# A change to a kernel

A Trainium2 kernel in raw Bass. Each change is traced through the code before it is run; then its result is given, and at the end why.

## The inputs

From the reference program:

~~~python
D_MODEL = 1024
BATCH = 1
SEQ = 256
DEPTH = 1
DEC_BATCH = 1
DEC_SEQ = 1024
PAST_LEN = 128
D_MIX = D_MODEL
POOL_WIDTH = D_MIX // 2
POOL_WINDOWS = (2, 4, 8, 16)
POOL_GROUP = POOL_WIDTH // len(POOL_WINDOWS)
MLSTM_WIDTH = D_MIX - POOL_WIDTH
MLSTM_HEADS = 4
MLSTM_HEAD_DIM = MLSTM_WIDTH // MLSTM_HEADS
CHUNK = 128
N_GATE_COLS = 4 * MLSTM_HEADS
OFF_POOL = 0
OFF_Q = OFF_POOL + POOL_WIDTH
OFF_K = OFF_Q + MLSTM_WIDTH
OFF_V = OFF_K + MLSTM_WIDTH
OFF_O = OFF_V + MLSTM_WIDTH
OFF_G = OFF_O + MLSTM_WIDTH
P_IN = OFF_G + N_GATE_COLS
N_GROUPS = 4
EXPERTS_PER_GROUP = 8
N_EXPERTS = N_GROUPS * EXPERTS_PER_GROUP
TOP_K_INNER = 2
D_EXPERT = D_MODEL // 2
MOE_BLOCK = 128
EPS = 1e-6
kernel_name = "hymba_pool_mlstm_hmoe_encoder"
_drawn_inputs = setup_inputs
def setup_inputs(seed: int = 0) -> dict:
    key = jax.random.key(seed)
    ks = jax.random.split(key, 20)
    f32 = jnp.float32
    nrm = lambda k, shape, s: jax.random.normal(k, shape, f32) * s
    H = MLSTM_HEADS
    i_bias = nrm(ks[6], (DEPTH, 2 * H), 0.1)
    f_bias = jnp.tile(jnp.linspace(3.0, 6.0, H, dtype=f32), 2)[None, :] + nrm(ks[7], (DEPTH, 2 * H), 0.1)
    return {
        "x_prompt": nrm(ks[0], (BATCH, SEQ, D_MODEL), 1.0),
        "x_sample": nrm(ks[1], (DEC_BATCH, DEC_SEQ, D_MODEL), 1.0),
        "norm1_g": 1.0 + nrm(ks[2], (DEPTH, D_MODEL), 0.05),
        "w_in": nrm(ks[3], (DEPTH, D_MODEL, P_IN), D_MODEL ** -0.5),
        "pool_w": nrm(ks[4], (DEPTH, len(POOL_WINDOWS), POOL_GROUP, POOL_GROUP), POOL_GROUP ** -0.5),
        "pool_scale": 1.0 + nrm(ks[5], (DEPTH, POOL_WIDTH), 0.1),
        "gate_b": jnp.concatenate([i_bias, f_bias], axis=-1),
        "head_norm_g": 1.0 + nrm(ks[8], (DEPTH, MLSTM_WIDTH), 0.05),
        "w_out": nrm(ks[9], (DEPTH, D_MIX, D_MODEL), D_MIX ** -0.5),
        "norm2_g": 1.0 + nrm(ks[10], (DEPTH, D_MODEL), 0.05),
        "router_group_w": nrm(ks[11], (DEPTH, D_MODEL, N_GROUPS), D_MODEL ** -0.5),
        "router_group_b": nrm(ks[12], (DEPTH, N_GROUPS), 0.01),
        "router_expert_w": nrm(ks[13], (DEPTH, D_MODEL, N_GROUPS, EXPERTS_PER_GROUP), D_MODEL ** -0.5),
        "router_expert_b": nrm(ks[14], (DEPTH, N_GROUPS, EXPERTS_PER_GROUP), 0.01),
        "expert_w_gate": nrm(ks[15], (DEPTH, N_EXPERTS, D_MODEL, D_EXPERT), D_MODEL ** -0.5),
        "expert_w_up": nrm(ks[16], (DEPTH, N_EXPERTS, D_MODEL, D_EXPERT), D_MODEL ** -0.5),
        "expert_w_down": nrm(ks[17], (DEPTH, N_EXPERTS, D_EXPERT, D_MODEL), D_EXPERT ** -0.5),
        "final_norm_g": 1.0 + nrm(ks[18], (D_MODEL,), 0.05),
    }
def setup_inputs(seed=0):
    import zlib
    import numpy as np
    out = dict(_drawn_inputs(seed))
    spreads = {}
    factors = {'router_group_b': 3.399, 'router_expert_b': 3.554}
    for name, (base, spread) in spreads.items():
        noise = np.random.default_rng([zlib.crc32(name.encode()), seed]).standard_normal(out[name].shape)
        drawn = base * np.exp(spread * noise) if base else spread * noise
        out[name] = __import__('jax').numpy.asarray(drawn.astype(out[name].dtype))
    for name, factor in factors.items():
        out[name] = (out[name] * factor).astype(out[name].dtype)
    return out
~~~

## The kernel

This version passes the check below. Parts that the changes do not touch are left out, as marked.

~~~python
from contextlib import ExitStack
import numpy as np
import concourse.bass as bass
from concourse import mybir
F32 = mybir.dt.float32
F32R = mybir.dt.float32r
BF16 = mybir.dt.bfloat16
I32 = mybir.dt.int32
ALU = mybir.AluOpType
ACT = mybir.ActivationFunctionType
AX = mybir.AxisListType
P = 128
KB = 1024
EPS = 1e-6
MASKED = -1e30
def build(nc, x_prompt, x_sample, norm1_g, w_in, pool_w, pool_scale, gate_b, head_norm_g, w_out,
# ... lines 17 to 20 left out
    T = S0 + S1
    NT = T // P
    C0 = S0 // P
    KD = D // P
    NG = pool_w.shape[1]
    WINDOWS = (2, 4, 8, 16)
    H = head_norm_g.shape[1] // P
    PW, MW = NG * P, H * P
    GR = router_group_w.shape[2]
    EPG = router_expert_w.shape[3]
    E = GR * EPG
    F = expert_w_gate.shape[3]
    KF = F // P
    NL = GR + E
    CAP = T
    SEGS = [(0, 512), (512, 512), (1024, 256)]
    assert (NT, KD, NG, H, KF, E) == (10, 8, 4, 4, 4, 32) and D == 1024
    xn2_dram = nc.dram_tensor("xn2_scratch", (T, D), F32).ap()
    y_dram = nc.dram_tensor("expert_rows", (2 * T + P, D), F32).ap()
    list_dram = nc.dram_tensor("row_lists", (E * CAP, 1), I32).ap()
    pooled_dram = nc.dram_tensor("pooledT", (PW, T), F32).ap()
    ogate_dram = nc.dram_tensor("ogateT", (MW, T), F32).ap()
# ... lines 43 to 48 left out
    def const(name, shape, dt=F32):
        size = int(np.prod(shape[1:])) * (2 if dt == BF16 else 4)
        off = top[0]
        top[0] += (size + 31) // 32 * 32
        return at(name, off, shape, dt)
    ident = const("ident", [P, P])
    identb = const("identb", [P, P], BF16)
    maskb = const("maskb", [P, 2, P], BF16)
    laterb = const("laterb", [P, P], BF16)
    onesb = const("onesb", [P, P], BF16)
    zero_row = const("zero_row", [64, P])
    edge = const("edge", [P, NG, 16])
    wpool = const("wpool", [P, NG, P])
    pscale = const("pscale", [P, NG])
    hgain = const("hgain", [P, H])
    gbias = const("gbias", [64, 2])
    rw = const("rw", [P, KD, NL])
    rbias = const("rbias", [P, NL])
    ramp_i = const("ramp_i", [P, EPG + E], I32)
    ramp = const("ramp", [P, EPG])
    ebase = const("ebase", [P, E])
    rowval = const("rowval", [P, 2, NT], I32)
    epsc = const("epsc", [P, 1])
    onec = const("onec", [P, 1])
    cols = const("cols", [P, NT, 3, 8])
    decay = const("decay", [P, 8, NT])
# ... lines 75 to 82 stand in the diff
    mlast = const("mlast", [64, NT])
    rgs = const("rgs", [P, NT, GR])
    rd21 = const("rd21", [P, NT])
    wts = const("wts", [P, 4, NT])
    chosen = const("chosen", [P, NT, E], BF16)
    half_steps = const("half_steps", [1, 4], I32)
    R0 = (top[0] + 63) // 64 * 64
    X0 = R0
    xT_hi = at("xT_hi", X0, [P, KD, T], F32R)
    xT_lo = at("xT_lo", X0 + 40 * KB, [P, KD, T], F32R)
# ... lines 93 to 97 left out
    qT = at("qT", Q0, [P, H, T], F32)
    kT = at("kT", Q0 + 20 * KB, [P, H, T], F32)
    v = at("v", Q0 + 40 * KB, [P, NT, H, P + 1], F32)
# ... lines 101 to 110 left out
    g_i, g_f, g_e, g_b, g_m = (at(n, A0 + 5 * KB * i, [64, T], F32)
                               for i, n in enumerate(("g_i", "g_f", "g_e", "g_b", "g_m")))
    V0 = Q0 + 40 * KB + 4 * NT * H * (P + 1)
# ... lines 114 to 118 left out
    state = at("state", X0 + 72 * KB, [P, 2, H, P + 1], F32)
# ... lines 120 to 137 left out
    og = at("og", X0 + 76 * KB, [P, 2, H, P], F32)
# ... lines 139 to 166 left out
    psum = nc.alloc_psum_tensor("psum", [P, 8, 512], F32)
# ... lines 168 to 170 left out
    with ctx:
        ctx.enter_context(nc.allow_non_contiguous_dma(reason="one word to a partition"))
        def sem(name):
            return ctx.enter_context(nc.semaphore(name))
        consts_in, g1_in, list_set = sem("consts_in"), sem("g1_in"), sem("list_set")
        x_load = [sem(f"x_load{i}") for i in range(3)]
        w_load = [sem(f"w_load{i}") for i in range(2)]
        ev_out = [sem(f"ev_out{i}") for i in range(4)]
        pool_step, consts_done, bias_zero, edges_done, gate_slot_zero = (
            sem(n) for n in ("pool_step", "consts_done", "bias_zero", "edges_done", "gate_slot_zero"))
        sq_done, root_done, xn_done, xt_ready, xhi_done, xlo_done = (
            sem(n) for n in ("sq_done", "root_done", "xn_done", "xt_ready", "xhi_done", "xlo_done"))
# ... lines 183 to 191 stand in the diff
        wohi_done, wolo_done = sem("wohi_done"), sem("wolo_done")
        c_in = [sem(f"c_in{i}") for i in range(2)]
        g2_in = sem("g2_in")
        xc_in = [sem(f"xc_in{i}") for i in range(2)]
        hsum_done, hss_done, hroot_done, hrecip_done, hn_done, hT_ready, mixf_done, mixhi_done, mixlo_done = (
            sem(n) for n in ("hsum_done", "hss_done", "hroot_done", "hrecip_done", "hn_done", "hT_ready", "mixf_done",
                             "mixhi_done", "mixlo_done"))
        out_ready, x1_done, x1root_done, xn2_done, xn2T_ready, xn2T_done, logits_ready, logits_taken = (
            sem(n) for n in ("out_ready", "x1_done", "x1root_done", "xn2_done", "xn2T_ready", "xn2T_done", "logits_ready",
# ... lines 201 to 220 left out
        U, G, O, K, Q, VV = 0, NG, NG + 1, NG + 1 + H, NG + 1 + 2 * H, NG + 1 + 3 * H
        NSL = VV + H
        COL = {U: 0, Q: PW, K: PW + MW, VV: PW + 2 * MW, O: PW + 3 * MW}
# ... lines 224 to 227 left out
        for first, count, kind in ((U, NG, "u"), (G, 1, "g"), (O, H, "o"), (K, H, "k"), (Q, H, "q")):
            for s in range(len(SEGS)):
                proj += [(kind, first + c, s) for c in range(count)]
                if kind == "o" and s < 2:
# ... lines 232 to 234 left out
        def act_results(n):
            return sum(kind in "ukq" for kind, _, _ in proj[:n])
# ... lines 237 to 249 left out
        for n, (kind, m, s) in enumerate(proj):
            if kind == "o":
# ... lines 252 to 286 left out
        def _(sp):
            def slice_in(m):
                if m >= 2:
                    sp.wait_ge(wlo_done, m - 1)
                if m == G:
                    sp.wait_ge(gate_slot_zero, 1)
                    for blk in range(4):
                        c = GATES + H * blk
                        sp.dma_start(w_st[:, m % 2, :, 32 * blk:32 * blk + H],
                                     w_in[0, :, c:c + H].rearrange("(p k) n -> p k n", k=KD)).then_inc(w_load[m % 2], 16)
# ... lines 297 to 303 left out
            for dst, src in (
# ... lines 305 to 309 left out
                (rbias[:, 0:GR], router_group_b[0:1, :].broadcast_to([P, GR])),
                (rbias[:, GR:NL], router_expert_b[0:1].rearrange("a g e -> a (g e)").broadcast_to([P, E])),
# ... lines 312 to 314 left out
            for d in range(2):
                for kind in range(2):
                    c = kind * 2 * H + d * H
                    sp.dma_start(gbias[32 * d:32 * d + H, kind:kind + 1],
                                 gate_b[0:1, c:c + H].rearrange("a h -> h a")).then_inc(consts_in, 16)
# ... lines 320 to 332 left out
            sp.dma_start(g2_b[:, :], norm2_g[0:1, :].broadcast_to([P, D])).then_inc(g2_in, 16)
# ... lines 334 to 371 left out
            last = 2 * n_half - 1
            for c in range(4):
                down_in(last_piece(last, c), last, c)
            sp.wait_ge(y_out, 32 * n_half)
            sp.dma_start(gf_b[:, :], final_norm_g.rearrange("(a d) -> a d", a=1).broadcast_to([P, D])).then_inc(gf_in, 16)
            for t in range(NT):
                for k in range(2):
                    sp.dma_start(f_y[:, t, k, :], y_dram[k * T + t * P:k * T + (t + 1) * P, :]).then_inc(f_in[t], 16)
# ... lines 380 to 384 left out
        def _(pool):
# ... lines 386 to 389 left out
            for t in range(3):
                x_in_tile(t)
                if t == 0:
                    pool.dma_start(g1_b[:, :], norm1_g[0:1, :].broadcast_to([P, D])).then_inc(g1_in, 16)
            pool.memset(gbias[:, :], 0.0).then_inc(bias_zero, 1)
            pool.memset(ident[:, :], 0.0).then_inc(pool_step, 1)
            pool.memset(epsc[:, :], EPS).then_inc(consts_done, 1)
            pool.memset(onec[:, :], 1.0).then_inc(consts_done, 1)
            pool.wait_ge(pool_step, 1)
            pool.affine_select(out=ident[:, :], in_=ident[:, :], compare_op=ALU.not_equal, fill=1.0, base=0,
                               pattern=[[-1, P]], channel_multiplier=1).then_inc(consts_done, 1)
            for t in range(3, NT):
                x_in_tile(t)
            pool.memset(zero_row[:, :], 0.0).then_inc(consts_done, 1)
            pool.memset(onesb[:, :], 1.0).then_inc(consts_done, 1)
# ... lines 405 to 408 left out
            pool.affine_select(out=identb[:, :], in_=identb[:, :], compare_op=ALU.not_equal, fill=1.0, base=0,
                               pattern=[[-1, P]], channel_multiplier=1).then_inc(consts_done, 1)
            for d, sign in enumerate((1, -1)):
                pool.affine_select(out=maskb[:, d, :], in_=maskb[:, d, :], compare_op=ALU.is_ge, fill=MASKED, base=0,
                                   pattern=[[sign, P]], channel_multiplier=-sign).then_inc(consts_done, 1)
            pool.affine_select(out=laterb[:, :], in_=laterb[:, :], compare_op=ALU.is_ge, fill=0.0, base=-1,
                               pattern=[[1, P]], channel_multiplier=-1).then_inc(consts_done, 1)
# ... lines 416 to 420 left out
            pool.iota(rowval[:, :, :], pattern=[[T, 2], [P, NT]], base=0, channel_multiplier=1).then_inc(consts_done, 1)
            pool.iota(sentinel[:, :], pattern=[[0, E * CAP // 80 // P], [1, P]], base=2 * T,
# ... lines 423 to 426 left out
            pool.tensor_copy(ramp[:, :], ramp_i[:, 0:EPG]).then_inc(consts_done, 1)
            pool.tensor_copy(ebase[:, :], ramp_i[:, EPG:EPG + E]).then_inc(consts_done, 1)
            pool.dma_start(list_dram.rearrange("(q n) a -> q (n a)", q=80), sentinel[:, :]).then_inc(list_set, 16)
            for i, (kind, c, s) in enumerate(ring):
                a, n = SEGS[s]
                dram = ogate_dram if kind == "o" else pooled_dram
# ... lines 433 to 435 left out
            for t in order:
                pool.wait_ge(h_done, complete_after(t))
                pool.tensor_tensor(h_fb[:, 0, t, :], h_fb[:, 0, t, :], h_fb[:, 1, t, :], ALU.add).then_inc(hsum_done, 1)
# ... lines 439 to 485 left out
                list_in(2 * j + 2, 0)
                rows_in(2 * j + 2, 0)
                rows_out(2 * j - 1, 1)
            rows_out(2 * n_half - 2, 0)
            rows_out(2 * n_half - 1, 1)
        @block.tensor
        def _(pe):
            def product3(out, a, b, start, stop):
                (a_hi, a_lo), (b_hi, b_lo) = a, b
# ... lines 495 to 502 stand in the diff
                    pe.wait_ge(xlo_done, t - 1)
                for k in range(KD):
                    last = pe.transpose(psum[:, 4 + 2 * (t % 2) + k // 4, (k % 4) * P:(k % 4 + 1) * P],
                                        xn[:, t % 2, k:D:KD], ident[:, :])
                last.then_inc(xt_ready, 1)
            pe.wait_ge(consts_done, 3)
            for t in range(4):
                x_transposes(t)
            def mix_pooled(g):
                pe.wait_ge(pooled, g + 1)
                for s in range(len(SEGS)):
# ... lines 514 to 519 left out
                    for col, seq, m in parts:
                        first = pos[seq] + a + col - (S0 if seq else 0)
                        last = pe.matmul(out[:, col:col + m], wpool[:, g, :], u_ext[:, g, first:first + m],
                                         start=True, stop=True)
                    last.then_inc(mixer_ready, 1)
            pe.wait_ge(consts_in, 16 * 11)
            for n, (kind, m, s) in enumerate(proj):
# ... lines 527 to 530 left out
                for k in range(KD):
                    last = product3(psum[:, n % 4, 0:length], (w_hi[:, m % 4, k, :], w_lo[:, m % 4, k, :]),
                                    (xT_hi[:, k, a:a + length], xT_lo[:, k, a:a + length]), k == 0, k == KD - 1)
                last.then_inc(proj_ready, 1)
                if n < NT - 4:
                    x_transposes(4 + n)
                for g in mixer_after.get(n, ()):
                    mix_pooled(g)
                if kind == "o" and n + 1 < NPROJ and proj[n + 1][0] == "k":
                    pe.wait_ge(ev_full, place["a", NG - 1, 2] + 1)
                    pe.wait_ge(rows_ready, 1)
                    for c in range(NT):
                        for kind, row in enumerate((g_m, g_i, g_b)):
                            o = (c % 3) * 108 + kind * 36
                            last = pe.transpose(psum[:, 4 + c // 3, o:o + 36], row[0:36, c * P:(c + 1) * P],
# ... lines 546 to 552 stand in the diff
                n = NPROJ + t
                if t == 0:
                    pe.wait_ge(wlo_done, NSL)
                bank_free(pe, n)
                for k in range(KD):
                    tok = slice(t * P, (t + 1) * P)
                    last = product3(psum[:, n % 4, :], (xT_hi[:, k, tok], xT_lo[:, k, tok]),
                                    (w_hi[:, :, k, :], w_lo[:, :, k, :]), k == 0, k == KD - 1)
                last.then_inc(proj_ready, 1)
            def unit_scores(n):
                step, pair, d, ck = unit(n)
                tok = slice(ck * P, (ck + 1) * P)
                heads = (2 * pair, 2 * pair + 1)
                if n >= 2:
                    pe.wait_ge(qi_done, n - 1)
                for hh_, h in enumerate(heads):
                    pe.transpose(psum[:, 4 * d, hh_ * P:(hh_ + 1) * P], kT[:, h, tok], ident[:, :])
                for hh_, h in enumerate(heads):
                    last = pe.matmul(psum[:, 4 * d, (2 + hh_) * P:(3 + hh_) * P], kT[:, h, tok], qT[:, h, tok],
                                     start=True, stop=True)
                last.then_inc(kq_ready, 1)
# ... lines 574 to 583 stand in the diff
                heads = (2 * pair, 2 * pair + 1)
                pe.wait_ge(qi_done, n + 1)
                if n >= 2:
                    pe.wait_ge(h_done, n - 1)
                    pe.wait_ge(state_done, n - 1)
                for hh_, h in enumerate(heads):
                    out = psum[:, 4 * d + 2, hh_ * (P + 1):(hh_ + 1) * (P + 1)]
                    pe.matmul(out, qi[:, d, hh_, :], state[:, d, h, :], start=True, stop=False)
                    last = pe.matmul(out, sT[:, d, hh_, :], v[:, ck, h, :], start=False, stop=True)
                if carries(step):
                    for hh_, h in enumerate(heads):
                        last = pe.matmul(psum[:, 4 * d + 3, hh_ * (P + 1):(hh_ + 1) * (P + 1)], uk[:, d, hh_, :],
                                         v[:, ck, h, :], start=True, stop=True)
                last.then_inc(kv_ready, 1)
            pe.wait_ge(v_took, NT)
            pe.wait_ge(v_ones, 1)
            pe.wait_ge(state_zero, 1)
            pe.wait_ge(cols_done, 1)
# ... lines 602 to 606 left out
            def h_transposes(i):
# ... lines 608 to 610 left out
                for k in range(H):
                    last = pe.transpose(psum[:, 4, k * P:(k + 1) * P], h_fb[:, 0, order[i], k * P:(k + 1) * P],
                                        ident[:, :])
                last.then_inc(hT_ready, 1)
            def out_rows(t, half):
# ... lines 616 to 619 left out
                for k in range(KD):
                    c = slice(half * 512, (half + 1) * 512)
                    last = product3(psum[:, 2 * (t % 2) + half, :], (mix_hi[:, t % 2, k, :], mix_lo[:, t % 2, k, :]),
                                    (wo_hi[:, k, c], wo_lo[:, k, c]), k == 0, k == KD - 1)
                if half == 1:
                    last.then_inc(out_ready, 1)
            def xn2_transposes(t):
# ... lines 627 to 629 left out
                for k in range(KD):
                    last = pe.transpose(psum[:, 5 + k // 4, (k % 4) * P:(k % 4 + 1) * P], xn2[:, t % 2, k:D:KD],
                                        ident[:, :])
                last.then_inc(xn2T_ready, 1)
            def router(t, ranks_read):
# ... lines 635 to 639 left out
                for k in range(KD):
                    last = pe.matmul(psum[:, 7, 0:NL], xn2T[:, k, :], rw[:, k, :], start=(k == 0), stop=(k == KD - 1))
                last.then_inc(logits_ready, 1)
# ... lines 643 to 650 left out
            pe.wait_ge(consts_done, N_CONST)
# ... lines 652 to 670 left out
            for t in range(NT):
                last = pe.matmul(psum[:, 7, 128:128 + E], onesb[:, :], chosen[:, t, :], start=(t == 0), stop=(t == NT - 1))
            last.then_inc(count_ready, 1)
            def ex_transposes(i, b):
                pe.wait_ge(gx_load[b], slot_loads(i, b))
                wait(pe, exlo_done, i)
                for k in range(KD):
                    last = pe.transpose(psum[:, 2 + k // 4, (k % 4) * P:(k % 4 + 1) * P], gx[:, b, k:D:KD], ident[:, :])
                last.then_inc(ext_ready, 1)
            def gate_up(i, b):
                pe.wait_ge(exlo_done, i + 1)
                wait(pe, h_ready, i)
                for c in range(8):
                    number, _, r, _ = gu_piece(i, c)
                    pe.wait_ge(elo_done, number + 1)
                    for kk in range(2):
                        k = 2 * (c // 2) + kk
                        last = product3(psum[:, c % 2, :], (ex_hi[:, b, k, :], ex_lo[:, b, k, :]),
                                        (e_hi[:, r, kk, :], e_lo[:, r, kk, :]), k == 0, k == KD - 1)
                    last.then_inc(piece_used, 1)
            def down(piece, i):
# ... lines 692 to 694 left out
                for c in range(4):
                    number, _, r, _ = piece(c)
                    pe.wait_ge(elo_done, number + 1)
                    for half in range(2):
                        last = product3(psum[:, 4 + half, :], (ht_hi[:, c, :], ht_lo[:, c, :]),
                                        (e_hi[:, r, half, :], e_lo[:, r, half, :]), c == 0, c == 3)
                    last.then_inc(piece_used, 1)
            def h_turn(i):
                pe.wait_ge(h_ready, i + 1)
                for k in range(KF):
                    last = pe.transpose(psum[:, 6, k * P:(k + 1) * P], hh[:, k:F:KF], ident[:, :])
                last.then_inc(ht_ready, 1)
# ... lines 707 to 723 left out
        def _(act):
            steps = [0]
            def link(ins):
                steps[0] += 1
                ins.then_inc(act_step, 1)
                act.wait_ge(act_step, steps[0])
            def w_part(m):
# ... lines 731 to 733 left out
                act.activation(w_hi[:, m % 4, :, :], w_st[:, m % 2, :, :], ACT.Copy).then_inc(whi_done, 1)
            def x_part(t):
                act.wait_ge(xt_ready, t + 1)
                b = 4 + 2 * (t % 2)
                for half in range(2):
                    ins = act.activation(xT_hi[:, 4 * half:4 * half + 4, t * P:(t + 1) * P],
                                         psum[:, b + half, :].rearrange("p (k n) -> p k n", k=4), ACT.Copy)
# ... lines 741 to 744 left out
            def take(n):
                kind, m, s = proj[n]
                a, length = SEGS[s]
                src = psum[:, n % 4, 0:length]
                if kind != "g":
                    act.wait_ge(proj_ready, n + 1)
                if kind == "u":
                    act.wait_ge(pads_zero, 1)
                    parts = [(0, pos[0], S0), (S0, pos[1], length - S0)] if s == 0 else [(0, pos[1] + a - S0, length)]
                    for col, first, w in parts:
                        ins = act.activation(u_ext[:, m, first:first + w], src[:, col:col + w], ACT.Copy)
                    ins.then_inc(act_took, 1)
                elif kind == "o":
                    i = place["o", m - O, s]
                    ring_slot(i)
                    act.activation(ev[:, i % 4, 0:length], src, ACT.Sigmoid).then_inc(ev_full, 1)
# ... lines 761 to 767 stand in the diff
                    act.activation(qT[:, m - Q, a:a + length], src, ACT.Copy).then_inc(act_took, 1)
                if s == len(SEGS) - 1 and m + 4 < NSL:
                    w_part(m + 4)
                if kind == "o" and m == O + 1 and s == 0:
                    act.wait_ge(g_abs, 1)
                    act.activation(g_e[:, :], g_e[:, :], ACT.Exp).then_inc(g_exp, 1)
                    act.wait_ge(g_exp, 1)
                    act.activation(g_e[:, :], g_e[:, :], ACT.Ln, bias=onec[0:64, :], scale=1.0).then_inc(g_ln, 1)
                for g in mixer_after.get(n, ()):
                    for s2 in range(len(SEGS)):
# ... lines 778 to 780 left out
                        act.activation(ev[:, i % 4, 0:SEGS[s2][1]], psum[:, 4 + (3 * g + s2) % 4, 0:SEGS[s2][1]],
                                       ACT.Copy, scale=pscale[:, g:g + 1]).then_inc(ev_full, 1)
            act.wait_ge(consts_done, 2)
# ... lines 784 to 800 left out
            act.wait_ge(turned, 1)
            act.wait_ge(dec_ready, 1)
            for b in range(4):
                cs = min(3, NT - 3 * b)
                for kind in range(3):
                    for d in range(2):
                        src = psum[:, 4 + b, 0:cs * 108].rearrange("p (c r) -> p c r", c=cs)
                        o = kind * 36 + 32 * d
                        act.activation(cols[:, 3 * b:3 * b + cs, kind, d * H:(d + 1) * H], src[:, :, o:o + H],
                                       ACT.Exp if kind else ACT.Copy)
            act.activation(decay[:, :, :], psum[:, 7, 256:256 + 2 * H * NT].rearrange("p (r c) -> p r c", r=2 * H),
                           ACT.Exp).then_inc(cols_done, 1)
            for t in range(NT):
                act.wait_ge(proj_ready, NPROJ + t + 1)
                src = psum[:, (NPROJ + t) % 4, :].rearrange("p (h n) -> p h n", h=H)
                if t == 0:
                    act.wait_ge(v_ones, 1)
                act.activation(v[:, t, 0:H - 1, 0:P], src[:, 1:H, :], ACT.Copy)
                act.activation(v[:, t, H - 1, 0:P], src[:, 0, :], ACT.Copy).then_inc(v_took, 1)
            for i in range(4):
                act.wait_ge(ev_out[i], 16 * len(ring[i::4]))
            act.wait_ge(cols_done, 1)
            def head_squares(i):
                t = order[i]
                act.wait_ge(hsum_done, i + 1)
                for h in range(H):
# ... lines 827 to 830 left out
            for n in range(NU):
# ... lines 832 to 838 left out
                for hh_ in range(2):
                    r = d * H + 2 * pair + hh_
                    ins = act.activation(uk[:, d, hh_, :], psum[:, 4 * d, hh_ * P:(hh_ + 1) * P], ACT.Copy,
# ... lines 842 to 846 left out
                for hh_ in range(2):
                    r = d * H + 2 * pair + hh_
                    ins = act.activation(wgt[:, d, hh_, :], psum[:, 4 * d + 1, hh_ * P:(hh_ + 1) * P], ACT.Exp,
                                         bias=cols[:, ck, 0, r:r + 1])
                ins.then_inc(wgt_done, 1)
                if n % 4 == 3 and step < KD:
                    i = step
                    act.wait_ge(wo_load[i % 2], 16 * (i // 2 + 1))
                    act.activation(wo_hi[:, i, :], w_st[:, i % 2, :, :].rearrange("p k n -> p (k n)"),
                                   ACT.Copy).then_inc(wohi_done, 1)
# ... lines 857 to 860 left out
            def norm_heads(i):
# ... lines 862 to 864 left out
                for h in range(H):
                    ins = act.activation(h_fb[:, 0, t, h * P:(h + 1) * P], h_fb[:, 0, t, h * P:(h + 1) * P], ACT.Copy,
                                         scale=hstat[:, 1, i, h:h + 1])
                ins.then_inc(hn_done, 1)
            def mix_hi_part(i):
# ... lines 870 to 872 left out
                act.activation(mix_hi[:, i % 2, :, :], mixf[:, i % 2, :, :], ACT.Copy).then_inc(mixhi_done, 1)
# ... lines 874 to 880 left out
            def xn2T_part(i):
# ... lines 882 to 884 left out
                for half in range(2):
                    ins = act.activation(xn2T[:, 4 * half:4 * half + 4, :],
                                         psum[:, 5 + half, :].rearrange("p (k n) -> p k n", k=4), ACT.Copy)
# ... lines 888 to 908 left out
            act.activation(rgs[:, :, :], rgs[:, :, :], ACT.Exp)
            act.activation(rd21[:, :], rd21[:, :], ACT.Exp).then_inc(wexp_done, 1)
            def hi_part(piece):
# ... lines 912 to 914 left out
                act.activation(e_hi[:, r, :, :], e_st[:, slot, :, :], ACT.Copy).then_inc(ehi_done, 1)
            def ex_hi_part(i, b):
                act.wait_ge(ext_ready, i + 1)
                for half in range(2):
                    ins = act.activation(ex_hi[:, b, 4 * half:4 * half + 4, :],
                                         psum[:, 2 + half, :].rearrange("p (k n) -> p k n", k=4), ACT.Copy)
                ins.then_inc(exhi_done, 1)
            def ht_hi_part(i):
                act.wait_ge(ht_ready, i + 1)
                act.activation(ht_hi[:, :, :], psum[:, 6, :].rearrange("p (k n) -> p k n", k=KF),
                               ACT.Copy).then_inc(hthi_done, 1)
            def y_half(i, b, whole):
                act.wait_ge(piece_used, whole)
                act.activation(yo[:, b, 0:512], psum[:, 4, :], ACT.Copy).then_inc(y_left, 1)
# ... lines 929 to 974 left out
        def _(dve):
            steps = [0]
            def link(ins):
                steps[0] += 1
                ins.then_inc(dve_step, 1)
                dve.wait_ge(dve_step, steps[0])
            def w_part(m):
                dve.wait_ge(whi_done, m + 1)
                dve.tensor_tensor(w_lo[:, m % 4, :, :], w_st[:, m % 2, :, :], w_hi[:, m % 4, :, :].bitcast(F32),
                                  ALU.subtract).then_inc(wlo_done, 1)
# ... lines 985 to 987 left out
            def x_part(t):
                dve.wait_ge(xhi_done, t + 1)
                b = 4 + 2 * (t % 2)
                for half in range(2):
                    k = slice(4 * half, 4 * half + 4)
                    ins = dve.tensor_tensor(xT_lo[:, k, t * P:(t + 1) * P],
                                            psum[:, b + half, :].rearrange("p (k n) -> p k n", k=4),
                                            xT_hi[:, k, t * P:(t + 1) * P].bitcast(F32), ALU.subtract)
# ... lines 996 to 1000 left out
            for t in range(NT):
# ... lines 1002 to 1005 left out
                dve.scalar_tensor_tensor(out=xn[:, t % 2, :], in0=x_in[:, t % 3, :], scalar=stat[:, 1, t:t + 1],
                                         in1=g1_b[:, :], op0=ALU.mult, op1=ALU.mult).then_inc(xn_done, 1)
# ... lines 1008 to 1012 left out
            def pool_group(g):
# ... lines 1014 to 1017 left out
                link(dve.tensor_tensor(ps_a[:, 1:PADW], src[:, 0:PADW - 1], src[:, 1:PADW], ALU.add))
                lo, hi, cur = 1, PADW, 0
                while 2 * r < w:
                    lo, hi = lo + r, hi - r
                    link(dve.tensor_tensor(bufs[1 - cur][:, lo:hi], bufs[cur][:, lo - r:hi - r],
                                           bufs[cur][:, lo + r:hi + r], ALU.add))
                    cur, r = 1 - cur, 2 * r
                sums = bufs[cur]
                for seq, length in enumerate((S0, S1)):
                    for c, e in ((pos[seq], 0), (pos[seq] + length - 8, 8)):
                        ins = dve.tensor_tensor(sums[:, c:c + 8], sums[:, c:c + 8], edge[:, g, e:e + 8], ALU.mult)
                link(ins)
                for seq, length in enumerate((S0, S1)):
                    a = pos[seq]
                    ins = dve.scalar_tensor_tensor(out=u_ext[:, g, a:a + length], in0=sums[:, a:a + length],
                                                   scalar=1.0 / w, in1=u_ext[:, g, a:a + length],
                                                   op0=ALU.mult, op1=ALU.subtract)
                ins.then_inc(pooled, 1)
            def by_direction(fn):
                fn(slice(0, 32), slice(0, T), slice(0, T))
                ins = None
                for a, b in ((0, S0), (S0, T)):
                    rev = slice(b - 1, a - 1 if a else None, -1)
                    ins = fn(slice(32, 64), slice(a, b), rev)
                return ins
            def turn(dst, src):
                return by_direction(lambda r, o, i: dve.tensor_copy(dst[r, o], src[r, i]))
# ... lines 1045 to 1048 left out
            def per_chunk(x):
                return x[:, :].unsqueeze(2).broadcast_to([64, NT, P])
            def chunked(x):
                return x[:, :].rearrange("p (c n) -> p c n", n=P)
            def gates_in(s, n):
# ... lines 1054 to 1057 left out
                dve.tensor_scalar(g_i[:, a:a + length], psum[0:64, n % 4, 0:length], gbias[:, 0:1], None, ALU.add)
                dve.tensor_scalar(g_f[:, a:a + length], psum[64:P, n % 4, 0:length], gbias[:, 1:2], None,
                                  ALU.add).then_inc(gates_took, 1)
            def gate_rows():
                dve.wait_ge(g_ln, 1)
                link(dve.scalar_tensor_tensor(out=g_f[:, :], in0=g_f[:, :], scalar=0.0, in1=g_e[:, :],
                                              op0=ALU.min, op1=ALU.subtract))
                turn(g_b, g_f)
                link(turn(g_e, g_i))
                for c in range(NT):
                    ins = dve.tensor_tensor_scan(g_f[:, c * P:(c + 1) * P], g_b[:, c * P:(c + 1) * P],
                                                 zero_row[:, :], 0.0, ALU.add, ALU.add)
                link(ins)
                dve.tensor_tensor(g_e[:, :], g_e[:, :], g_f[:, :], ALU.subtract)
                dve.memset(mprev[:, :], 0.0)
                link(dve.memset(g_b[:, :], 0.0))
                b_end, move = ends(g_f), starts(g_b)
                dve.tensor_copy(move[:, 1:C0], b_end[:, 0:C0 - 1])
                link(dve.tensor_copy(move[:, C0 + 1:NT], b_end[:, C0:NT - 1]))
                for a, b in ((0, S0), (S0, T)):
                    ins = dve.tensor_tensor_scan(g_m[:, a:b], g_b[:, a:b], g_e[:, a:b], 0.0, ALU.add, ALU.max)
                link(ins)
                m_end = ends(g_m)
# ... lines 1081 to 1088 stand in the diff
                link(dve.tensor_tensor(chunked(g_f), chunked(g_e), per_chunk(mlast), ALU.subtract))
                link(turn(g_m, g_e))
                link(turn(g_e, g_i))
                link(turn(g_i, g_b))
                turn(g_b, g_f)
                dve.tensor_tensor(mlast[:, :], mprev[:, :], mlast[:, :], ALU.subtract).then_inc(rows_ready, 1)
# ... lines 1095 to 1100 stand in the diff
                    dve.wait_ge(gates_took, 3)
                    dve.scalar_tensor_tensor(out=g_e[:, :], in0=g_f[:, :], scalar=-1.0, in1=g_f[:, :],
                                             op0=ALU.mult, op1=ALU.min).then_inc(g_abs, 1)
                    dve.wait_ge(edges_done, N_EDGE)
                    pool_group(0)
                    pool_group(1)
                    gate_rows()
                    pool_group(2)
                    pool_group(3)
            dve.wait_ge(e_inter_done, 1)
            dve.memset(v[:, :, :, P:P + 1], 1.0).then_inc(v_ones, 1)
            dve.wait_ge(proj_ready, NPROJ + NT)
            dve.memset(state[:, :, :, :], 0.0).then_inc(state_zero, 1)
            def pair_of(x):
                return x[:, 0:2 * (P + 1)].rearrange("p (h n) -> p h n", h=2)
            def weighted(n):
                step, pair, d, ck = unit(n)
                tok = slice(ck * P, (ck + 1) * P)
                dve.wait_ge(wgt_done, n + 1)
                if n >= 2:
                    dve.wait_ge(kv_ready, n - 1)
                dve.tensor_tensor(sT[:, d, :, :], psum[:, 4 * d, 2 * P:4 * P].rearrange("p (h n) -> p h n", h=2),
                                  wgt[:, d, :, :], ALU.mult).then_inc(s_done, 1)
                dve.tensor_tensor(qi[:, d, :, :], qT[:, 2 * pair:2 * pair + 2, tok],
                                  psum[:, 4 * d + 1, 2 * P:4 * P].rearrange("p (h n) -> p h n", h=2),
                                  ALU.mult).then_inc(qi_done, 1)
            def heads_out(n):
                step, pair, d, ck = unit(n)
                r = d * H + 2 * pair
# ... lines 1130 to 1133 left out
                link(dve.scalar_tensor_tensor(out=dn[:, d, :], in0=num[:, :, P], scalar=-1.0,
                                              in1=dn[:, d, :], op0=ALU.mult, op1=ALU.max))
                dve.reciprocal(rdn[:, d, :], dn[:, d, :]).then_inc(rdn_done, 1)
                if carries(step):
                    for hh_ in range(2):
                        ins = dve.scalar_tensor_tensor(
                            out=state[:, d, 2 * pair + hh_, :], in0=state[:, d, 2 * pair + hh_, :],
                            scalar=decay[:, r + hh_, step:step + 1],
                            in1=psum[:, 4 * d + 3, hh_ * (P + 1):(hh_ + 1) * (P + 1)], op0=ALU.mult, op1=ALU.add)
# ... lines 1143 to 1146 left out
                dve.tensor_tensor(h_fb[:, d, ck, 2 * pair * P:(2 * pair + 2) * P].rearrange("p (h n) -> p h n", h=2),
                                  num[:, :, 0:P], rdn[:, d, :].unsqueeze(2).broadcast_to([P, 2, P]),
                                  ALU.mult).then_inc(h_done, 1)
            dve.wait_ge(cols_done, 1)
            for n in range(NU + 1):
# ... lines 1152 to 1155 left out
                if n % 4 == 0 and 1 <= n // 4 <= KD:
                    i = n // 4 - 1
                    dve.wait_ge(wohi_done, i + 1)
                    dve.tensor_tensor(wo_lo[:, i, :], w_st[:, i % 2, :, :].rearrange("p k n -> p (k n)"),
                                      wo_hi[:, i, :].bitcast(F32), ALU.subtract).then_inc(wolo_done, 1)
            def mix(i):
# ... lines 1162 to 1164 left out
                for k in range(H):
                    ins = dve.scalar_tensor_tensor(out=mixf[:, b, NG + k, :], in0=psum[:, 4, k * P:(k + 1) * P],
                                                   scalar=hgain[:, k:k + 1], in1=og[:, b, k, :],
                                                   op0=ALU.mult, op1=ALU.mult)
                ins.then_inc(mixf_done, 1)
            def mix_lo_part(i):
                b = i % 2
                dve.wait_ge(mixhi_done, i + 1)
                dve.tensor_tensor(mix_lo[:, b, :, :], mixf[:, b, :, :], mix_hi[:, b, :, :].bitcast(F32),
                                  ALU.subtract).then_inc(mixlo_done, 1)
            def residual(i):
# ... lines 1176 to 1179 left out
                dve.tensor_tensor(x1_t, x1_t, two(2 * b), ALU.add).then_inc(x1_done, 1)
            def second_norm(i):
# ... lines 1182 to 1189 left out
                dve.scalar_tensor_tensor(out=xn2[:, b, :], in0=x1[:, t, :], scalar=stat[:, 3, i:i + 1],
                                         in1=g2_b[:, :], op0=ALU.mult, op1=ALU.mult).then_inc(xn2_done, 1)
# ... lines 1192 to 1197 left out
            def first_max(values, n, top, key, one_hot):
                link(dve.tensor_reduce(top, values, AX.X, ALU.max))
                link(dve.scalar_tensor_tensor(out=eq[:, 0:n], in0=values, scalar=top, in1=ramp[:, EPG - n:EPG],
                                              op0=ALU.is_ge, op1=ALU.mult))
                link(dve.tensor_reduce(key, eq[:, 0:n], AX.X, ALU.max))
                link(dve.tensor_scalar(one_hot, ramp[:, EPG - n:EPG], key, None, ALU.is_equal))
            def route(t):
                dve.wait_ge(logits_ready, t + 1)
                wait(dve, chosen_done, t)
                dve.tensor_tensor(rt[:, 16:16 + NL], psum[:, 7, 0:NL], rbias[:, :], ALU.add).then_inc(logits_taken, 1)
                dve.wait_ge(logits_taken, t + 1)
                first_max(lg, GR, gtop, gr, oh_g)
                dve.tensor_scalar(rgs[:, order[t], :], lg, gtop, None, ALU.subtract)
                by_group = emask.rearrange("p (g e) -> p g e", g=GR)
                link(dve.tensor_tensor(by_group, el.rearrange("p (g e) -> p g e", g=GR),
                                       oh_g.unsqueeze(2).broadcast_to([P, GR, EPG]), ALU.mult))
                link(dve.tensor_reduce(esel, emask.rearrange("p (g e) -> p e g", g=GR), AX.X, ALU.add))
                first_max(esel, EPG, etop, er, oh_e[:, 0:EPG])
                link(dve.scalar_tensor_tensor(out=esel2, in0=oh_e[:, 0:EPG], scalar=MASKED, in1=esel,
                                              op0=ALU.mult, op1=ALU.add))
                first_max(esel2, EPG, etop2, er, oh_e[:, EPG:2 * EPG])
                dve.tensor_tensor(rd21[:, order[t]:order[t] + 1], etop2, etop, ALU.subtract)
                for k in range(2):
                    ins = dve.tensor_tensor(both[:, k * E:(k + 1) * E].rearrange("p (g e) -> p g e", g=GR),
                                            oh_g.unsqueeze(2).broadcast_to([P, GR, EPG]),
                                            oh_e[:, k * EPG:(k + 1) * EPG].unsqueeze(1).broadcast_to([P, GR, EPG]),
                                            ALU.mult)
                link(ins)
                dve.tensor_tensor(chosen[:, t, :], both[:, 0:E], both[:, E:2 * E], ALU.add).then_inc(chosen_done, 1)
            def list_rows(t):
                dve.wait_ge(rank_ready, t + 1)
                wait(dve, slots_done, t)
                link(dve.tensor_tensor(rank, psum[:, 7, 64:64 + E], ebase[:, :], ALU.add))
                link(dve.tensor_tensor(prod.rearrange("p (k e) -> p k e", k=2), both.rearrange("p (k e) -> p k e", k=2),
                                       rank.unsqueeze(1).broadcast_to([P, 2, E]), ALU.mult))
                link(dve.tensor_reduce(slot_f, prod.rearrange("p (k e) -> p k e", k=2), AX.X, ALU.add))
# ... lines 1234 to 1237 left out
            dve.wait_ge(consts_done, N_CONST)
# ... lines 1239 to 1258 left out
            link(dve.tensor_scalar(half_steps[0:1, 1:2], rt[0:1, 330:331], -1.0, None, ALU.add))
# ... lines 1260 to 1263 left out
            dve.tensor_scalar(wts[:, 1, :], rd21[:, :], 1.0, None, ALU.add)
            link(dve.tensor_reduce(wts[:, 0, :], rgs[:, :, :], AX.X, ALU.add))
            link(dve.tensor_tensor(wts[:, 2, :], wts[:, 0, :], wts[:, 1, :], ALU.mult))
            link(dve.reciprocal(wts[:, 0, :], wts[:, 2, :]))
            link(dve.tensor_tensor(wts[:, 1, :], wts[:, 0, :], rd21[:, :], ALU.mult))
            def lo_part(piece):
                number, slot, r, _ = piece
                dve.wait_ge(ehi_done, number + 1)
                dve.tensor_tensor(e_lo[:, r, :, :], e_st[:, slot, :, :], e_hi[:, r, :, :].bitcast(F32),
                                  ALU.subtract).then_inc(elo_done, 1)
            def ex_lo_part(i, b):
                dve.wait_ge(exhi_done, i + 1)
                for half in range(2):
                    k = slice(4 * half, 4 * half + 4)
                    ins = dve.tensor_tensor(ex_lo[:, b, k, :], psum[:, 2 + half, :].rearrange("p (k n) -> p k n", k=4),
                                            ex_hi[:, b, k, :].bitcast(F32), ALU.subtract)
                ins.then_inc(exlo_done, 1)
            def ht_lo_part(i):
                dve.wait_ge(hthi_done, i + 1)
                dve.tensor_tensor(ht_lo[:, :, :], psum[:, 6, :].rearrange("p (k n) -> p k n", k=KF),
                                  ht_hi[:, :, :].bitcast(F32), ALU.subtract).then_inc(htlo_done, 1)
            def source_rows(i, b):
# ... lines 1286 to 1289 left out
                dve.tensor_scalar(row_f[:, 1:2], row_f[:, 0:1], float(T), float(T), ALU.is_ge, ALU.mult).then_inc(row_step, 1)
                dve.wait_ge(row_step, 3 * i + 2)
                dve.tensor_tensor(row_f[:, 2:3], row_f[:, 0:1], row_f[:, 1:2], ALU.subtract).then_inc(row_step, 1)
                dve.wait_ge(row_step, 3 * i + 3)
                dve.tensor_scalar(row_g[:, b:b + 1], row_f[:, 2:3], float(T - 1), None, ALU.min).then_inc(row_done, 1)
# ... lines 1295 to 1300 left out
            def hidden(i):
                dve.wait_ge(sg_done, i + 1)
                wait(dve, ht_ready, i)
                dve.tensor_tensor(hh[:, :], psum[:, 1, :], sg[:, :], ALU.mult).then_inc(h_ready, 1)
# ... lines 1305 to 1344 left out
            def final_sum(t):
                dve.wait_ge(f_in[t], 32)
                link(dve.scalar_tensor_tensor(out=x1[:, t, :], in0=f_y[:, t, 0, :], scalar=wts[:, 0, t:t + 1],
                                              in1=x1[:, t, :], op0=ALU.mult, op1=ALU.add))
                dve.scalar_tensor_tensor(out=x1[:, t, :], in0=f_y[:, t, 1, :], scalar=wts[:, 1, t:t + 1],
                                         in1=x1[:, t, :], op0=ALU.mult, op1=ALU.add).then_inc(f_sum, 1)
            def final_norm(t):
# ... lines 1352 to 1355 left out
                dve.scalar_tensor_tensor(out=x1[:, t, :], in0=x1[:, t, :], scalar=wts[:, 3, t:t + 1],
                                         in1=gf_b[:, :], op0=ALU.mult, op1=ALU.mult).then_inc(f_done, 1)
# ... lines 1358 to 1365 left out
def kernel(**inputs):
# ... lines 1367 to 1372 left out
    for name in _INS:
        a = _np.ascontiguousarray(inputs[name])
        arrays[f"in_{name}_dram"] = a
        args.append(nc.dram_tensor(f"in_{name}_dram", a.shape, _mybir.dt.from_np(a.dtype), kind="ExternalInput").ap())
    for i, name in enumerate(("x_prompt", "x_sample")):
        args.append(nc.dram_tensor(f"out_{i}_dram", inputs[name].shape, _mybir.dt.float32, kind="ExternalOutput").ap())
# ... lines 1379 to 1381 left out
~~~

## The check

Each version is built for the chip and then run in the instruction-level simulator with its race detector on. The run must end, and the outputs must be finite and agree with the reference within bounds. A version can fail by a data race, a semaphore race, a deadlock, NaN or inf, wrong values, a read of memory that it has not written, or a refusal by the build. The simulator fills memory that was never written with NaN and refuses most reads of bytes that still belong to an earlier tile.

## Change 1, to the kernel above

~~~diff
--- before.py
+++ after.py
@@ -75,8 +75,9 @@
     stat = const("stat", [P, 4, NT])
     hstat = const("hstat", [P, 2, NT, H])
     slot_i = const("slot_i", [P, NT, 2], I32)
-    tok_rows = const("tok_rows", [P, T])
-    negm, e_inter = tok_rows[0:64], tok_rows[64:P]
+    row_picks = const("row_picks", [P, 8], F32R)
+    e_inter = const("e_inter", [P, T], F32R)
+    negm = const("negm", [P, T], F32R)
     rt = at("rt", top[0] - 4 * T, [P, 512], F32)
     sentinel = at("sentinel", top[0] - 4 * T, [80, E * CAP // 80], I32)
     mprev = const("mprev", [64, NT])
@@ -183,9 +184,9 @@
         pads_zero, whi_done, wlo_done, proj_ready, act_took, gates_took, v_took = (
             sem(n) for n in ("pads_zero", "whi_done", "wlo_done", "proj_ready", "act_took", "gates_took", "v_took"))
         pooled, mixer_ready, ev_full = sem("pooled"), sem("mixer_ready"), sem("ev_full")
-        g_abs, g_exp, g_ln, rows_ready, turned, dec_ready, cols_done, v_ones, state_zero, e_inter_done = (
+        g_abs, g_exp, g_ln, rows_ready, turned, dec_ready, cols_done, v_ones, state_zero, e_inter_exp, e_inter_hi, e_inter_done = (
             sem(n) for n in ("g_abs", "g_exp", "g_ln", "rows_ready", "turned", "dec_ready", "cols_done", "v_ones",
-                             "state_zero", "e_inter_done"))
+                             "state_zero", "e_inter_exp", "e_inter_hi", "e_inter_done"))
         kq_ready, nm_ready, uk_done, wgt_done, s_done, qi_done, kv_ready, rdn_done, state_done, h_done = (
             sem(n) for n in ("kq_ready", "nm_ready", "uk_done", "wgt_done", "s_done", "qi_done", "kv_ready", "rdn_done", "state_done", "h_done"))
         wo_load = [sem(f"wo_load{i}") for i in range(2)]
@@ -495,8 +496,10 @@
                 pe.matmul(out, a_hi, b_hi, start=start, stop=False)
                 pe.matmul(out, a_hi, b_lo, start=False, stop=False)
                 return pe.matmul(out, a_lo, b_hi, start=False, stop=stop)
-            def picks(row):
-                return ident[:, row:row + 1].broadcast_to([P, P])
+            def picks(r):
+                return row_picks[:, r:r + 1].broadcast_to([P, P])
+            def one_row(row):
+                return ident[0:64, row:row + 1].broadcast_to([64, P])
             def x_transposes(t):
                 pe.wait_ge(xn_done, t + 1)
                 if t >= 2:
@@ -546,7 +549,7 @@
                                                 ident[0:36, 0:36])
                     last.then_inc(turned, 1)
                     for r in range(2 * H):
-                        last = pe.matmul(psum[:, 7, 256 + r * NT:256 + (r + 1) * NT], picks(32 * (r // H) + r % H)[0:64], mlast[:, :],
+                        last = pe.matmul(psum[:, 7, 256 + r * NT:256 + (r + 1) * NT], one_row(32 * (r // H) + r % H), mlast[:, :],
                                          start=True, stop=True)
                     last.then_inc(dec_ready, 1)
             for t in range(NT):
@@ -574,10 +577,10 @@
                 for hh_, h in enumerate(heads):
                     out = psum[:, 4 * d + 1, hh_ * P:(hh_ + 1) * P]
                     pe.matmul(out, identb[:, :], maskb[:, d, :], start=True, stop=False)
-                    pe.matmul(out, picks(32 * d + h), tok_rows[:, tok], start=False, stop=True)
+                    pe.matmul(out, picks(d * H + h), negm[:, tok], start=False, stop=True)
                 for hh_, h in enumerate(heads):
                     last = pe.matmul(psum[:, 4 * d + 1, (2 + hh_) * P:(3 + hh_) * P],
-                                     picks(64 + 32 * d + h), tok_rows[:, tok], start=True, stop=True)
+                                     picks(d * H + h), e_inter[:, tok], start=True, stop=True)
                 last.then_inc(nm_ready, 1)
             def unit_rows(n):
                 step, pair, d, ck = unit(n)
@@ -761,7 +764,9 @@
                 elif kind == "k":
                     if m == K and s == 0:
                         act.wait_ge(dec_ready, 1)
-                        act.activation(e_inter, g_e[:, :], ACT.Exp).then_inc(e_inter_done, 1)
+                        act.activation(g_e[:, :], g_e[:, :], ACT.Exp).then_inc(e_inter_exp, 1)
+                        act.wait_ge(e_inter_exp, 1)
+                        act.activation(e_inter[0:64, :], g_e[:, :], ACT.Copy).then_inc(e_inter_hi, 1)
                         act.wait_ge(e_inter_done, 1)
                     act.activation(kT[:, m - K, a:a + length], src, ACT.Copy, scale=float(P) ** -0.5).then_inc(act_took, 1)
                 elif kind == "q":
@@ -1081,8 +1086,15 @@
                 for a, b in ((0, C0), (C0, NT)):
                     dve.tensor_tensor(mprev[:, a + 1:b], m_end[:, a:b - 1], b_end[:, a:b - 1], ALU.add)
                 link(dve.tensor_copy(mlast[:, :], m_end))
+                dve.wait_ge(consts_done, 3)
                 dve.wait_ge(list_set, 16)
-                by_direction(lambda r, o, i: dve.tensor_scalar(negm[r, o], g_m[r, i], -1.0, None, ALU.mult))
+                link(by_direction(lambda r, o, i: dve.tensor_scalar(negm[r, o], g_m[r, i], -1.0, None, ALU.mult)))
+                by_direction(lambda r, o, i: dve.scalar_tensor_tensor(
+                    out=negm[64 + r.start:64 + r.stop, o], in0=g_m[r, i], scalar=-1.0, in1=negm[r, o].bitcast(F32),
+                    op0=ALU.mult, op1=ALU.subtract))
+                for d in range(2):
+                    dve.tensor_tensor(row_picks[:, d * H:(d + 1) * H], ident[:, 32 * d:32 * d + H],
+                                      ident[:, 64 + 32 * d:64 + 32 * d + H], ALU.add)
                 dve.tensor_tensor(chunked(g_i), per_chunk(mprev), chunked(g_m), ALU.subtract)
                 link(dve.scalar_tensor_tensor(out=g_b[:, :], in0=g_f[:, :], scalar=-1.0, in1=g_m[:, :],
                                               op0=ALU.mult, op1=ALU.subtract))
@@ -1095,6 +1107,10 @@
             for n, (kind, m, s) in enumerate(proj):
                 if kind == "g":
                     gates_in(s, n)
+                if kind == "k" and m == K and s == 0:
+                    dve.wait_ge(e_inter_hi, 1)
+                    dve.tensor_tensor(e_inter[64:P, :], g_e[:, :], e_inter[0:64, :].bitcast(F32),
+                                      ALU.subtract).then_inc(e_inter_done, 1)
                 if s == len(SEGS) - 1 and m + 4 < NSL:
                     w_part(m + 4)
                 if kind == "g" and s == len(SEGS) - 1:
~~~

### Trace

1. Hunks in order.
- Constants: `tok_rows` [P, T] goes. In come `row_picks` [P, 8], `e_inter` [P, T] and `negm` [P, T], all F32R. `rt` and `sentinel` keep `top[0] - 4 * T`.
- Semaphores: adds `e_inter_exp` and `e_inter_hi`; `e_inter_done` stays.
- PE helpers: `picks(r)` reads `row_picks`; the new `one_row` reads `ident[0:64]`.
- PE decay matmuls into bank 7: `one_row` against `mlast`.
- PE unit matmuls into bank 4d+1: `picks(d * H + h)` against `negm` and `e_inter`.
- ACT, first `k` take: exp in place in `g_e`, copy to `e_inter[0:64]`, wait for `e_inter_done`.
- DVE `gate_rows`: extra `consts_done` wait, high and low halves of `negm`, two `row_picks` writes.
- DVE projection loop: `e_inter[64:P]` written at (k, K, 0), incrementing `e_inter_done`.

2. Where do the overlays land? T = 1280, so 4T = 5120 bytes, a multiple of 32. `negm` is the last const before `rt`, so `rt` and `sentinel` start exactly at `negm`. `sentinel` is [80, 512] I32, 2048 bytes on partitions 0 to 79, so it overlaps both halves of `negm`. Both halves are written after `dve.wait_ge(list_set, 16)`, the completion of the DMA that reads `sentinel`. The DMA's full count of 16 means that its data has landed, as the Trainium skill's DMA page states. `row_picks` and `e_inter` lie below the overlay. `rt` is written in `route`, after `logits_ready`, whose chain runs through the output rows and the `h_done` results of the units that read `negm`. That overlay is ordered.

3. Space. The constants grow by 5120 + 32 bytes per partition. `R0` follows `top[0]`, so every big buffer moves up. The lines that fix `Q0`, `A0` and the end of the layout are left out, so no total can be formed. This remains an open risk.

4. Does `negm` hold a correct split? `by_direction` issues three pieces: rows 0:32 forward, then rows 32:64 for tokens 0:256 and 256:1280 with reversed input. The first call writes F32R `-g_m`. The second writes partitions 64:96 and 96:128 with `g_m * -1 - negm[r, o]`, where `in0` uses the reversed `i` and `in1` the forward `o`, which matches how the high half was stored. The result is the rounding residue. All 128 partitions and all 1280 columns are covered, so no unwritten byte meets a zero weight in the matmul.

5. Is the low half a same-engine read-after-write hazard? The VectorE page warns that DRAIN does not make one safe and that a semaphore is needed. The high half is wrapped in `link(by_direction(...))`, which increments on the last piece and waits. Could the first two pieces be outstanding when the last one completes? The PSUM page of the Trainium skill describes VectorE as a strict FIFO queue, but that concerns issue order. Completion order is better tested by the datapath: VectorE's page says the next instruction does not start until the pipe empties unless the ops are not held. Pieces two and three write quadrant 1 after quadrant 0, so piece two is a held instruction by its input quadrant and waits for piece one. Piece three reads and writes the same quadrant as piece two, streaming behind it in one pipeline, and its own last element is 1024 columns later. The semaphore after it covers all three, since it is on the last of them and VectorE's queue is strict FIFO.

6. Are the DVE operands legal? In the low-half op both SBUF inputs start at partition 0, or both at 32; the output starts at 64 or 96. In `row_picks` both inputs are `ident` from partition 0. For `e_inter[64:P]` both inputs start at partition 0. No instruction has two SBUF inputs in different quadrants, so the hang condition on the VectorE page is never armed.

7. `row_picks`. For d = 0 it sums `ident[:, 0:4]` and `ident[:, 64:68]`; for d = 1, `ident[:, 32:36]` and `ident[:, 96:100]`. Column d*4+h thus has ones at partitions 32d+h and 64+32d+h: r = 0 gives 0 and 64, r = 7 gives 35 and 99. Those are the high and low rows. All 8 columns are written. `ident` is complete at `consts_done` 3: two memsets and the diagonal select are its first three increments, and DVE waits for 3 before reading.

8. Does PE see `negm` and `row_picks`? Both precede several `link` waits and the `rows_ready` increment on DVE; PE waits `rows_ready` 1 before the turning transposes and reads them much later. The overwrite `turn(g_m, g_e)` follows the low-half reads of `g_m` with two linked ops between, so it is ordered.

9. `e_inter`. ACT waits `dec_ready`, which follows PE's wait on `rows_ready`, so DVE's `g_e` writes are over. PE transposes `g_m`, `g_i`, `g_b`, never `g_e`. ACT's exp increments `e_inter_exp`, ACT waits 1, then copies to the high half and increments `e_inter_hi`. DVE waits that and computes `g_e - hi`. All of `e_inter` is written. The in-place exp loses nothing, because after it only these two reads of `g_e` appear.

10. Can ACT and DVE now block each other? Slots are U 0-3, G 4, O 5-8, K 9-12, Q 13-16. DVE reaches (k, 9, 0) after `w_part(9)` to `w_part(12)`, issued at (o, 5..8, 2), and after all `pool_group` calls and `gate_rows`. PE therefore has the weights and pooled data for the first `k` product, and ACT has handled every earlier take. PE passes `rows_ready`, gives `dec_ready`, gives `proj_ready` n+1; ACT gives `e_inter_hi`; DVE gives `e_inter_done`; ACT continues. Nothing in that chain needs a later DVE instruction. It happens once, with every semaphore ending at 1. No cycle.

11. Is gate memory reused too soon? ACT's first `kT` write follows `act.wait_ge(e_inter_done, 1)`, now after DVE's last read of `g_e`. DVE's memset of `v` also waits `e_inter_done`. The wait still covers the final reader. PE's unit matmuls wait `cols_done`, set by ACT after that wait, so both halves of `e_inter` are visible.

12. Matmul forms. `picks` and both moving tiles are F32R, K = 128, N = 128, written by engines as F32R. The `one_row` pair is F32, 64 partitions each, shape [64, 128] by [64, 10], the same values as before. In bank 4d+1 the mask matmul starts each `negm` group and the F32R one closes it, before the next start clears the bank's bits; finished data is kept. The stationary step of 0 was already used, but with F32; the Trainium skill does not say anything against it for F32R.

13. Values. A one times high plus a one times low restores `-g_m` and the exponential to near fp32 accuracy, since each half is stored already rounded to F32R. Using the earlier single F32 rows or this pair differs only in the last bits. The unused gate rows stay finite, as they fed the same full-height sums before.

14. Forecast. No certain fault was found. The riskiest new access is DVE's low half of `e_inter`, which reads `g_e`, against DVE's memset of `v`, closed by `dve.wait_ge(e_inter_done, 1)`. What remains is the 5152-byte growth in an unseen layout, and F32R operand rules. A pass is expected.

Verdict before the run: it passes the check (chance of passing: 80 in 100).

### Result

The version passed the check.

## Why change 1 passed

A near version deadlocked:

~~~text
DeadlockException: Deadlock detected!
simulate(): machine quiescent with 70 timeline(s) still parked — deadlock:
  core 0 I-191: parked on SemWait { wait: SyncWait { sync_type: semaphore, id: 125, ant_name: Some("wlo_done"), wait_mode: sem_ge_imm, wait_value: Some(14), wait_reg: None }, receive_overhead_ns: 0 }
  core 0 I-1942: parked on SemWait { wait: SyncWait { sync_type: semaphore, id: 127, ant_name: Some("act_took"), wait_mode: sem_ge_imm, wait_value: Some(13), wait_reg: None }, receive_overhead_ns: 29 }
~~~

From that version to this one:

~~~diff
--- before.py
+++ after.py
@@ -1108,4 +1108,8 @@
                 if kind == "g":
                     gates_in(s, n)
+                if kind == "k" and m == K and s == 0:
+                    dve.wait_ge(e_inter_hi, 1)
+                    dve.tensor_tensor(e_inter[64:P, :], g_e[:, :], e_inter[0:64, :].bitcast(F32),
+                                      ALU.subtract).then_inc(e_inter_done, 1)
                 if s == len(SEGS) - 1 and m + 4 < NSL:
                     w_part(m + 4)
@@ -1120,7 +1124,4 @@
                     pool_group(2)
                     pool_group(3)
-            dve.wait_ge(e_inter_hi, 1)
-            dve.tensor_tensor(e_inter[64:P, :], g_e[:, :], e_inter[0:64, :].bitcast(F32),
-                              ALU.subtract).then_inc(e_inter_done, 1)
             dve.wait_ge(e_inter_done, 1)
             dve.memset(v[:, :, :, P:P + 1], 1.0).then_inc(v_ones, 1)
~~~

The easiest place to break was the new round trip between ACT and DVE at the first `k` take. ACT increments `e_inter_hi`, then stops at `act.wait_ge(e_inter_done, 1)`. This version lets DVE answer at `if kind == "k" and m == K and s == 0:`, before any weight slice that depends on a later ACT take.

The near version answered after the projection loop. Inside that loop DVE reaches `w_part(13)` at (k, 9, 2) and runs `dve.wait_ge(whi_done, m + 1)`, value 14. ACT issues its own `w_part(13)` only in its (k, 9, 2) take, behind the wait on `e_inter_done`. Each engine waits for the other.

The message shows the consequences. The twelve `u` takes give `act_took` 12, and the first `k` take, held at the wait, would give 13. It is product 27, so product 31 reuses its bank; I-1942 is likely PE waiting there. `wlo_done` stays at 13, so I-191, waiting for 14, is likely the load queue at `slice_in(15)`, `sp.wait_ge(wlo_done, m - 1)`. The excerpt prints neither the ACT nor the DVE wait.

The deciding rule comes from the code: an answer must not stand behind an instruction that needs the asker's later work.

The trace in hindsight. The forecast was right. Step 10 decided it: it placed `w_part(9)` to `w_part(12)` before (k, 9, 0) and found that the chain "needs a later DVE instruction" nowhere, which is the property the near version lacks. Step 11 closes the reuse of the gate memory.

Recounted: 5152 bytes of growth, 512 `sentinel` columns, slots K at 9 and Q at 13.

Step 3 rested on the left-out layout; the pass settles that it fits. Step 12 left the F32R stationary operand with step 0 open; the build and simulator accept it, with the chip not run. Step 13's finite unused rows are settled in simulation only.

To carry over. When one engine's queue stops for another engine's answer inside a software-pipelined loop, find every wait ahead of the answer in the answering queue and check that none needs work that the stopped engine issues later.
